# A change to a kernel

A Trainium2 kernel in raw Bass. Each change is traced through the code before it is run; then its result is given, and at the end why.

## The inputs

From the reference program:

~~~python
D_MODEL = 1024
BATCH = 1
SEQ = 512
DEPTH = 1
N_META = 16
HEAD_DIM = 64
SWA_Q_HEADS = D_MODEL // (2 * HEAD_DIM)
SWA_KV_HEADS = max(SWA_Q_HEADS // 4, 1)
SWA_GROUP = SWA_Q_HEADS // SWA_KV_HEADS
FOX_HEADS = D_MODEL // (2 * HEAD_DIM)
SWA_Q_W = SWA_Q_HEADS * HEAD_DIM
SWA_KV_W = SWA_KV_HEADS * HEAD_DIM
FOX_W = FOX_HEADS * HEAD_DIM
D_MIX = SWA_Q_W + FOX_W
OFF_QA = SWA_Q_W
OFF_KA = OFF_QA + SWA_KV_W
OFF_VA = OFF_KA + SWA_KV_W
OFF_QB = OFF_VA + FOX_W
OFF_KB = OFF_QB + FOX_W
OFF_VB = OFF_KB + FOX_W
D_PROJ = OFF_VB + FOX_HEADS
WINDOW = 128
BLOCK = 128
N_BUCKETS = 32
MAX_DISTANCE = 128
D_FF = -(-8 * D_MODEL // (3 * 256)) * 256
EPS = 1e-6
NEG_INF = -1e30
DEPTH_2 = 2
CONF_WIDTH = 512
CONF_KERNEL = 31
SC_WIDTH = 512
SC_KERNEL = 3
MLA_HEADS = 8
QK_NOPE = 64
QK_ROPE = 32
V_HEAD = 64
Q_LORA = 384
KV_LORA = 256
MLA_WIDTH = MLA_HEADS * V_HEAD
ROPE_THETA = 10000.0
Q_BLOCK = 128
N_BRANCH = 3
LN_EPS = 1e-5
RMS_EPS = 1e-6
ADA_SCALE = 0.5
def setup_inputs(seed=0):
    out = dict(first_inputs(seed))
    for name, value in second_inputs(seed + 1).items():
        if name != "x":
            out[name + "_2"] = value
    return out
def setup_inputs(seed=0):
    import zlib
    import numpy as np
    out = dict(_drawn_inputs(seed))
    spreads = {}
    factors = {'sinks': 8.0,
     'b_ada_2': 4.742,
     'conv_a_w_2': 3.335,
     'conv_a_b_2': 8.0,
     'ln_a_g_2': 8.0,
     'ln_a_b_2': 8.0,
     'w_a_out_2': 3.112,
     'q_norm_g_2': 8.0,
     'kv_norm_g_2': 8.0,
     'w_uq_2': 8.0,
     'w_ukv_2': 5.327,
     'w_c_out_2': 5.282}
    for name, (base, spread) in spreads.items():
        noise = np.random.default_rng([zlib.crc32(name.encode()), seed]).standard_normal(out[name].shape)
        drawn = base * np.exp(spread * noise) if base else spread * noise
        out[name] = __import__('jax').numpy.asarray(drawn.astype(out[name].dtype))
    for name, factor in factors.items():
        out[name] = (out[name] * factor).astype(out[name].dtype)
    return out
~~~

## The kernel

This version passes the check below. Parts that the changes do not touch are left out, as marked.

~~~python
import math
from contextlib import ExitStack
import numpy as np
import concourse.bass as bass
from concourse import mybir
ALU = mybir.AluOpType
ACT = mybir.ActivationFunctionType
AX = mybir.AxisListType
F32 = mybir.dt.float32
F32R = mybir.dt.float32r
I32 = mybir.dt.int32
P = 128
T = 512
NM = 16
D = 1024
KD = D // P
DH = 64
HEADS = 8
FF = 2816
KF = FF // P
NB = T // P
LAYERS = 2
# ... lines 23 to 26 left out
MLA_SCALE = (64 + 32) ** -0.5
# ... lines 28 to 31 left out
SLOT = 2048
NBUF = 3
# ... lines 34 to 38 left out
N_SLOTS = SLOTS1 + LAYERS * SLOTS2
ROW_W, ROW_M = 384, 272
ROW = ROW_W + ROW_M
# ... lines 42 to 44 left out
V_LAG, V_LAB = V_CAB + KC, V_CAB + 2 * KC
# ... lines 46 to 50 left out
KEYS = T + 3 * NM
# ... lines 52 to 56 left out
    def add(self, k=1):
        self.n += k
# ... lines 59 to 66 left out
class Chain:
    def __init__(self, eng, sem, base=0):
        self.eng, self.sem, self.base, self.n = eng, sem, base, 0
# ... lines 70 to 75 left out
    def link(self, ins):
        self.need(self.mark(ins))
# ... lines 78 to 86 left out
HC = T // 2
# ... lines 88 to 90 left out
FOX_BATCHES = BATCHES // 2
S_Q2, S_QA, S_OF, S_OW = 6, 7, 9, 11
# ... lines 93 to 98 stand in the diff
    n1 = KD * (Q2_TILES + QA_TILES)
    if i < n1:
        t = i // KD
        return t, i % KD, KD, S_Q2 + t // 2, t % 2
    t = (i - n1) // 4
    return Q2_TILES + QA_TILES + t, (i - n1) % 4, 4, S_OF + t // 4, t % 4
def tiles_ended(j):
    return [dense_step(i)[0] for i in range(dense_until(j - 1), dense_until(j))
            if dense_step(i)[1] == dense_step(i)[2] - 1]
# ... lines 108 to 110 left out
def batch_blocks(j):
    first = j // 2 % 2 == 0
# ... lines 113 to 117 left out
def batch_columns(j):
    first, second = batch_blocks(j)
# ... lines 120 to 122 left out
def batch_turned(j):
    first, second = batch_blocks(j)
# ... lines 125 to 129 left out
def program(nc, a, out):
    ctx = ExitStack()
    with ctx:
        base = (nc.sbuf_base + 31) // 32 * 32
        at = [base]
        def sb_at(name, shape, dt, offset):
            assert offset + 4 * int(np.prod(shape[1:])) <= nc.sbuf_usable_end // 32 * 32, name
            return nc.alloc_sbuf_tensor_at(name, shape, dt, offset=offset)
        def sb(name, shape, dt=F32, offset=None):
            if offset is not None:
                at[0] = offset
            t = sb_at(name, shape, dt, at[0])
            at[0] += (4 * int(np.prod(shape[1:])) + 31) // 32 * 32
            return t
        def sem(name):
            return ctx.enter_context(nc.semaphore(name))
        h = sb("h", [P, KD, T])
        o_xh = at[0]
        Xh1 = sb("Xh1", [P, KD, NM + T], F32R)
# ... lines 149 to 155 stand in the diff
        w_raw = sb("w_raw", [P, NBUF, SLOT])
        w_lo = sb_at("w_lo", [P, NBUF, SLOT], F32R, o_wlo)
        o_whi = at[0]
        w_hi = sb("w_hi", [P, NBUF, SLOT], F32R)
        ident = sb("ident", [P, P])
        ones = sb("ones", [P, P])
        mask = sb("mask", [P, NM + 384 + P])
        vec1 = sb("vec1", [P, 4 * KD])
        vec2 = sb("vec2", [P, LAYERS, NV2])
        ropec = sb("ropec", [P, 4])
        ada = sb("ada", [P, LAYERS * 24])
        eps = sb("eps", [P, 2])
        pos = sb_at("pos", [P, T], I32, at[0])
        rope_q = sb("rope_q", [P, T])
# ... lines 170 to 176 stand in the diff
        rinv = sb("rinv", [P, 4])
        esink = sb("esink", [P, 4])
        ada_sum = sb("ada_sum", [P, 2])
# ... lines 180 to 185 stand in the diff
        nsink = sb("nsink", [P, 8])
        tab = sb("tab", [33, 8])
# ... lines 188 to 191 left out
        R0 = at[0] = in_phase(at[0])
        o_qb = at[0]
        Qb = sb("Qb", [P, HEADS, T])
        Qa = sb("Qa", [P, 4, T])
        o_kb = at[0]
        Kb = sb("Kb", [P, HEADS, NM + T])
        o_ka = at[0]
        at[0] += 4 * KEYS
        V = sb("V", [P, NB, 640])
        Vm = sb("Vm", [P, 640])
        y1 = sb_at("y1", [P, KD, T], F32, o_qb)
# ... lines 203 to 215 left out
        o_end = at[0]
        brow = sb_at("brow", [P, 1, ROW], F32, o_qb)
        tabb_hi = sb("tabb_hi", [33, HEADS, REPS], F32R, offset=o_p)
        o_hot = at[0]
        onehot = sb("onehot", [33, ROW])
        onehot_r = sb_at("onehot_r", [33, ROW], F32R, o_hot)
        tabb_lo = sb("tabb_lo", [33, HEADS, REPS], F32R)
        assert at[0] <= o_end
# ... lines 224 to 230 stand in the diff
        fx = sb("fx", [P, NB + 1, 8])
        fa = sb("fa", [P, NB + 1, 8])
        ls = sb("ls", [P, NB + 1, 8])
        Ka = [sb_at("Ka0", [P, KEYS], F32, o_ka), sb("Ka1", [P, KEYS])]
        cum = sb("cum", [8, NM + T], offset=o_p + 10816)
        ncum = sb("ncum", [8, NM + T], offset=o_p + 10816 + 2112)
        sqm = sb_at("sqm", [P, KD, NM], F32, o_p + 10816)
# ... lines 238 to 251 left out
        o_yc = at[0]
        yc_h = sb("yc_h", [P, KC, T], F32R)
        yc_l = sb("yc_l", [P, KC, T], F32R)
        o_cg = at[0]
        cg = sb("cg", [P, KC, T])
        o_ain = at[0]
        ain = sb("ain", [P, KC, TAPS - 1 + T])
        o_ring = at[0] = in_phase(at[0])
        ag = sb("ag", [P, KC, T])
# ... lines 261 to 266 stand in the diff
        lat_l = sb("lat_l", [P, 5, T], F32R)
        krope = sb("krope", [P, 2, T])
        assert at[0] <= o_cg
        cacc = sb("cacc", [P, KC, T], offset=R0)
        o_bx = at[0]
        bx = sb("bx", [P, KC, CB - 1 + T])
        o_yb = at[0] = in_phase(at[0])
# ... lines 274 to 288 left out
        def bank(b, n=T, p0=0, p1=P, c0=0):
            return ps[p0:p1, b * T + c0:b * T + c0 + n]
        def vec(L, c):
            return vec2[:, bass.ds(L, 1), c]
        B_O, B_ST = 6, 7
        def sum_banks(L, c):
            return (3, 4) if c == 0 else (0, 1) if L + 1 < LAYERS else (2, 5)
        def spread_banks(L, c):
            return (B_O, B_ST) if c == 0 else (0, 1) if L + 1 < LAYERS else (3, 4)
        LAT_BANK = (2, 3, 4, 5, 0, 6)
        VC_BANK = (4, 5, 0, 1)
        consts_in = sem("consts_in")
# ... lines 301 to 306 stand in the diff
        w_landed = [sem(f"w_landed{i}") for i in range(NBUF)]
        w_hi_done = sem("w_hi_done")
        w_lo_done = sem("w_lo_done")
        tile_full = sem("tile_full")
        slot_done = sem("slot_done")
        bank_read = [sem("bank_read0"), sem("bank_read1")]
# ... lines 313 to 315 left out
        factor_done = sem("factor_done")
        r_spread = sem("r_spread")
# ... lines 318 to 322 left out
        r_copied = sem("r_copied")
# ... lines 324 to 328 left out
        t_ready = sem("t_ready")
        hi_done = sem("hi_done")
        lo_done = sem("lo_done")
# ... lines 332 to 334 left out
        meta_sq = sem("meta_sq")
        meta_sum = sem("meta_sum")
        meta_full = sem("meta_full")
        meta_rt = sem("meta_rt")
        wf_ready = sem("wf_ready")
# ... lines 340 to 348 left out
        va_copied = sem("va_copied")
        va_turned = sem("va_turned")
        v_read = sem("v_read")
        rows_out = sem("rows_out")
        pads_zero = sem("pads_zero")
# ... lines 354 to 403 left out
        scratch = nc.dram_tensor("bias_scratch", (HEADS, P * ROW + ROW), F32, kind="Internal").ap()
        block = ctx.enter_context(nc.Block())
        N_CONST = 6
        @block.sync
# ... lines 408 to 416 stand in the diff
            for c in range(2):
                for i in range(4):
                    sp.wait_ge(ln_out, KD * c + 2 * i + 2)
                    sp.dma_start(out[:, 2 * i:2 * i + 2, HC * c:HC * (c + 1)],
                                 h[:, 2 * i:2 * i + 2, HC * c:HC * (c + 1)]).then_inc(out_done, 16)
            sp.wait_ge(out_done, 128)
# ... lines 423 to 429 stand in the diff
                nc.gpsimd.memset(pad, 0.0).then_inc(pads_zero, 1)
            pool.wait_ge(x_in[3], 16)
            for dst, src in ((mask, "mask"), (vec2, "vec2"), (ropec, "ropec"), (cum_tri, "cum_tri")):
                view = dst[:, :, :] if len(dst.shape) == 3 else dst[:, :]
                pool.dma_start(view, a[src]).then_inc(consts_in, 16)
            pool.dma_start(bfb[:, :], a["b_forget"].partition_broadcast(P)).then_inc(consts_in, 16)
            pool.dma_start(sinkb[:, :], a["sinks"].partition_broadcast(P)).then_inc(consts_in, 16)
            pool.dma_start(pos[:, :], a["positions"].partition_broadcast(P)).then_inc(pos_in, 16)
            def add_up(n, norm, tiles):
# ... lines 439 to 442 left out
                pool.wait_ge(s0, c0)
                pool.wait_ge(s1, c1)
                nc.gpsimd.tensor_tensor(acc[:, :], first, second, ALU.add).then_inc(sq_added, 2)
# ... lines 446 to 458 left out
            def skew(dst, c0, n):
                src = scratch[:, c0:c0 + P * (ROW - 1)].rearrange("h (p r) -> p h r", r=ROW - 1)[:, :, 0:n]
# ... lines 461 to 504 left out
        def _(pe):
# ... lines 506 to 539 left out
            def token_sums(norm, n_added, late, b):
                pe.wait_ge(sq_added, n_added)
                if norm:
                    pe.wait_ge(rt_done, norm)
                for t in range(NB):
                    last = nc.tensor.matmul(bank(b, 1, c0=t), acc[:, t * P:(t + 1) * P], ones[:, 0:1], start=t == 0,
                                            stop=not late and t == NB - 1)
                for i in late:
                    pe.wait_ge(sq_ready, KD * norm + i + 1)
                    for t in range(NB):
                        last = nc.tensor.matmul(bank(b, 1, c0=t), sq[:, i % 2, t * P:(t + 1) * P], ones[:, 0:1],
                                                start=False, stop=i == KD - 1 and t == NB - 1)
                last.then_inc(sum_full, 1)
            def spread(n, b):
                pe.wait_ge(factor_done, n)
                for t in range(NB):
                    last = nc.tensor.matmul(bank(b, P, c0=P * t), ri[:, t:t + 1].to_broadcast([P, P]), ident[:, :],
                                            start=True, stop=True)
                last.then_inc(r_spread, 1)
# ... lines 559 to 566 left out
            HALF = (NM + T) // 2
# ... lines 568 to 570 left out
            def keys_tile(g, j):
                wait_fill(fills, j)
                for k in range(KD):
# ... lines 574 to 576 left out
                    for half in range(2):
                        last = mm3(bank(2 * j + half, HALF), whi, wlo, *joined(k, half), k == 0, k == KD - 1)
                last.then_inc(tile_full if j == 0 else slot_done, 1)
            pe.wait_ge(init_done, 1)
# ... lines 581 to 594 stand in the diff
            for k in range(KD):
                pe.wait_ge(lo_done, k + 1)
                split_ready(0, k // 2)
                for j in range(2):
                    whi, wlo = w(0, k * 2 * P + j * P)
                    for half in range(2):
                        n = HC if half else NM + HC
# ... lines 602 to 611 stand in the diff
            pe.wait_ge(va_copied, 1)
            for t in range(NB):
                nc.tensor.transpose(bank(4, P, c0=P * t), va[:, NM + t * P:NM + (t + 1) * P], ident[:, :])
            nc.tensor.transpose(bank(5, P, 0, NM), va[:, 0:NM], ident[:, :]).then_inc(va_turned, 1)
            split_ready(1)
            keys_tile(1, 0)
            pe.wait_ge(logits_read, 1)
# ... lines 619 to 674 left out
            def swa_scores(j):
                i, kv = (j - FOX_BATCHES) // 4, j % 2
# ... lines 677 to 705 left out
            def values(j):
# ... lines 707 to 709 left out
                first, second = batch_blocks(j)
# ... lines 711 to 936 left out
            for L in range(LAYERS):
# ... lines 938 to 1092 left out
                for c in range(2):
                    cs = slice(HC * c, HC * (c + 1))
                    for j in range(2):
# ... lines 1096 to 1108 left out
                        last.then_inc(slot_done if c == 1 and j == 1 else tile_full, 1)
# ... lines 1110 to 1116 left out
        def _(sc):
            def act_(o_, i_, f, **kw):
                return nc.scalar.activation(o_, i_, f, **kw)
# ... lines 1120 to 1126 stand in the diff
                last = act_(w_hi[:, g % NBUF, c], w_raw[:, g % NBUF, c], ACT.Copy)
                last.then_inc(w_hi_done, 4 if part is None else 1)
            def square(src, n, k, width=D):
                if not (isinstance(n, int) and n < 2):
                    sc.wait_ge(sq_added, n - 1)
                act_(sq[:, k % 2, :], src, ACT.Square, scale=width ** -0.5).then_inc(sq_ready, 1)
            def root(norm, e=0):
                sc.wait_ge(sum_full, norm + 1)
                act_(R[:, :], bank(B_ST), ACT.Sqrt, bias=eps[:, e:e + 1]).then_inc(rt_done, 1)
            def hi(dst, n, k, src=None):
                sc.wait_ge(t_ready, n + 1)
                act_(dst, tmp[:, k % 2, :] if src is None else src, ACT.Copy).then_inc(hi_done, 1)
            def full(tf, g, last):
                if last:
                    sc.wait_ge(slot_done, g + 1)
                else:
                    tf.add()
# ... lines 1144 to 1150 stand in the diff
            def bias_rows():
                sc.wait_ge(brow_full, 1)
                act_(brow[:, 0, 0:ROW_W], bank(4, ROW_W), ACT.Copy)
                act_(brow[:, 0, ROW_W:ROW], bank(5, ROW_M), ACT.Copy).then_inc(brow_done, 1)
            def token_root(norm, b):
                sc.wait_ge(sum_full, norm + 1)
# ... lines 1157 to 1237 stand in the diff
                sc.wait_ge(max_done, j + 1)
                if j >= 2:
                    sc.wait_ge(t_full, j - 1)
                if j >= FOX_BATCHES:
                    i = batch_head(j) - HEADS
                    hs = i // 2 + 4 * (i % 2)
                    act_(esink[:, k0:k0 + 2], nmax[:, k0:k0 + 2], ACT.Exp, bias=sinkb[:, hs:hs + 1]
                         ).then_inc(sink_done, 1)
                for i, (_, n, c0, r0) in enumerate(batch_columns(j)):
                    act_(Pr[:, j % 2, r0:r0 + n], ps[:, base + c0:base + c0 + n], ACT.Exp, scale=-1.0,
                         bias=nmax[:, k0 + i:k0 + i + 1], accum_out=rsum[:, k0 + i:k0 + i + 1]).then_inc(exp_done, 1)
            def turned_copy(j):
# ... lines 1250 to 1254 left out
                act_(PT[:, j % 2, 0:n], ps[:, c + 2 * P:c + 2 * P + n], ACT.Copy)
                act_(PTm[0:NM, j % 2, :], ps[0:NM, c:c + 2 * P], ACT.Copy).then_inc(pt_done, 1)
            def out_hi(i):
                sc.wait_ge(pv_done, 2 * (i + 1))
                if i == 4:
# ... lines 1260 to 1274 stand in the diff
            for j in range(BATCHES):
                if j % 2:
                    turned_copy(j)
                if j + 1 < BATCHES:
                    exps(j + 1)
# ... lines 1280 to 1286 stand in the diff
                    out_hi(j // 4 - 1)
            out_hi(7)
            act_(warm[:, :], eps[:, 0:1], ACT.Sqrt)
            for s in range(S_OW, S_GU):
                for j in range(4):
                    full(tf, s, j == 3)
# ... lines 1293 to 1300 left out
            for j in range(KD):
                sc.wait_ge(t_ready, KD + j + 1)
                act_(Xh[:, j, :], h[:, j, :], ACT.Identity, scale=vec1[:, 2 * KD + j:2 * KD + j + 1]
                     ).then_inc(hi_done, 1)
# ... lines 1305 to 1332 left out
            def down_square(j, c):
                cs = slice(HC * c, HC * (c + 1))
                if c == 0:
                    full(tf, SLOTS1 - 1, False)
                    src = bank(j, HC)
                else:
# ... lines 1339 to 1342 left out
                    src = y[:, j, cs]
# ... lines 1344 to 1386 left out
            for L in range(LAYERS):
# ... lines 1388 to 1507 left out
                for s in range(4):
# ... lines 1509 to 1516 left out
                    if s == 1:
# ... lines 1518 to 1520 left out
                        for t in range(KC):
                            sc.wait_ge(ln_mid, KC * L + (t + 1))
                            act_(cacc[:, t, :], cacc[:, t, :], ACT.Silu, scale=vec(L, V_LAG + t),
                                 bias=vec(L, V_LAB + t)).then_inc(ya_act, 1)
# ... lines 1525 to 1550 left out
                def half_x(j, c):
# ... lines 1552 to 1556 left out
                    else:
                        sc.wait_ge(x_norm, 2 * KD * (L + 1) + (KD * c + j + 1))
                        for dst in (Xf, Xh):
                            last = act_(dst[:, j, cs], h[:, j, cs], ACT.Identity, scale=lnp[:, 0, j:j + 1],
                                        bias=lnp[:, 1, j:j + 1])
# ... lines 1562 to 1594 left out
        def _(ve):
            own = Chain(ve, dve_own)
            def tt(o_, a_, b_, op):
                return nc.vector.tensor_tensor(o_, a_, b_, op)
            def ts(o_, a_, s1, s2, op0, op1=None):
                return nc.vector.tensor_scalar(o_, a_, s1, s2, op0, op1) if op1 is not None else \
                    nc.vector.tensor_scalar(o_, a_, s1, s2, op0)
            def stt(o_, a_, s_, b_, op0, op1):
                return nc.vector.scalar_tensor_tensor(o_, a_, s_, b_, op0, op1)
            def slot_lo(g, part=None):
                if g >= N_SLOTS:
                    return
                ve.wait_ge(w_hi_done, 4 * g + (4 if part is None else part + 1))
                c = slice(0, SLOT) if part is None else slice(part * SLOT // 4, (part + 1) * SLOT // 4)
                last = tt(w_lo[:, g % NBUF, c], w_raw[:, g % NBUF, c], w_hi[:, g % NBUF, c], ALU.subtract)
                last.then_inc(w_lo_done, 4 if part is None else 1)
            def rest(n, k, xh, xl, src=None):
                ve.wait_ge(hi_done, n + 1)
                tt(xl, tmp[:, k % 2, :] if src is None else src, xh, ALU.subtract).then_inc(lo_done, 1)
            def split(items, n0, k0):
                for i, (pre, _, _) in enumerate(items):
                    if not (isinstance(n0, int) and n0 + i < 2):
                        ve.wait_ge(lo_done, n0 + (i - 1))
                    pre(tmp[:, (k0 + i) % 2, :]).then_inc(t_ready, 1)
# ... lines 1619 to 1621 left out
            def split_input(pre, n0):
                for j in range(KD):
                    pre(Xf[:, j, :], j).then_inc(t_ready, 1)
                    if j:
                        rest(n0 + (j - 1), 0, Xh[:, j - 1, :], Xl[:, j - 1, :], src=Xf[:, j - 1, :])
                rest(n0 + (KD - 1), 0, Xh[:, KD - 1, :], Xl[:, KD - 1, :], src=Xf[:, KD - 1, :])
            def inv_root(norm):
                ve.wait_ge(rt_done, norm + 1)
                own.link(nc.vector.reciprocal(R[:, :], R[:, :]))
            def full(tf, g, last):
                if last:
                    ve.wait_ge(slot_done, g + 1)
                else:
# ... lines 1635 to 1640 stand in the diff
            nc.vector.memset(fx[:, NB, :], 0.0)
            ve.wait_ge(init_done, 1)
# ... lines 1643 to 1676 stand in the diff
            nc.vector.tensor_copy(onehot_r[:, :], onehot[:, :])
# ... lines 1678 to 1683 stand in the diff
            nc.vector.tensor_copy(Vm[0:NM, 0:P], bank(5, P, 0, NM)).then_inc(v_read, 1)
            ve.wait_ge(consts_in, 16 * N_CONST)
# ... lines 1686 to 1705 stand in the diff
            for part in (TWO_PI_1, TWO_PI_2, TWO_PI_3):
# ... lines 1707 to 1712 stand in the diff
            ts(ncum[:, 0:NM], cum[:, 0:NM], -1.0, None, ALU.mult).then_inc(cum_done, 1)
            ts(ncum[:, NM:NM + T], cum[:, NM:NM + T], -1.0, None, ALU.mult).then_inc(cum_done, 1)
# ... lines 1715 to 1728 stand in the diff
                ve.wait_ge(s_full, j + 1)
                for i, (b, n, c0, _) in enumerate(batch_columns(j)):
                    if j < FOX_BATCHES:
                        add, first = mask[:, 384 - P * b:384 - P * b + n], 3e38
                    else:
                        hd = batch_head(j) - HEADS
                        hs = hd // 2 + 4 * (hd % 2)
                        add, first = (bias1 if b else bias0)[:, hs, :], nsink[:, hs:hs + 1]
# ... lines 1737 to 1756 left out
            def out_lo(i):
                ve.wait_ge(o_hi, i + 1)
                tt(ol[i], bank(B_O + i % 2), oh[i], ALU.subtract).then_inc(o_lo, 1)
            maxima(0)
            for j in range(BATCHES):
                normed(j)
                if j + 1 == FOX_BATCHES:
                    ve.wait_ge(bias_in, 80)
# ... lines 1765 to 1770 stand in the diff
                    out_lo(j // 4 - 1)
            out_lo(7)
            def add_y_square(j):
                ve.wait_ge(sq_ready, KD + j + 1)
                if j == 1:
                    ve.wait_ge(sum_full, 1)
                    tt(acc[:, :], sq[:, 0, :], sq[:, 1, :], ALU.add).then_inc(sq_added, 2)
                else:
                    ve.wait_ge(sq_added, KD + j)
                    tt(acc[:, :], acc[:, :], sq[:, j % 2, :], ALU.add).then_inc(sq_added, 1)
            tf.n = TF1 - (2 * KD - 1) - KF - (S_GU - S_OW) * 3
            for s in range(S_OW, S_GU):
                for j in range(4):
                    full(tf, s, j == 3)
                    n = 4 * (s - S_OW) + j
                    tt(y1[:, n, :], bank(j), y1[:, n, :], ALU.add).then_inc(bank_read[j % 2], 1)
# ... lines 1787 to 1798 left out
            def add_square(j):
                ve.wait_ge(sq_ready, 2 * KD + j + 1)
                if j == 1:
                    tt(acc[:, :], sq[:, 0, :], sq[:, 1, :], ALU.add).then_inc(sq_added, 2)
                elif j > 1:
                    ve.wait_ge(sq_added, 2 * KD + j)
                    tt(acc[:, :], acc[:, :], sq[:, j % 2, :], ALU.add).then_inc(sq_added, 1)
            token_roots(1)
            ve.sem_inc(sq_added, 1)
            ve.wait_ge(r_spread, 2)
            for j in range(KD):
                own.link(stt(tmp[:, j % 2, :], y1[:, j, :], vec1[:, KD + j:KD + j + 1], bank(5), ALU.mult, ALU.mult))
                tt(h[:, j, :], h[:, j, :], tmp[:, j % 2, :], ALU.add).then_inc(t_ready, 1)
# ... lines 1812 to 1816 left out
            for part in range(2):
                slot_lo(S_GU + 2, part)
# ... lines 1819 to 1825 stand in the diff
                nc.vector.tensor_tensor_reduce(prod, ada_w[:, par, :], cact[:, :], 1.0, 0.0, ALU.mult, ALU.add,
# ... lines 1827 to 1829 left out
            def down_lo(q):
                for kk in range(2):
                    ve.wait_ge(ah_done, 2 * q + kk + 1)
                    r = 2 * (q % 2) + kk
                    tt(act_l[:, r, :], act[:, 2 * q + kk, :], act_h[:, r, :], ALU.subtract).then_inc(al_done, 1)
            for t in range(KF):
                full(tf, S_GU + t, False)
                b = 2 * (t % 2)
                tt(tmp[:, t % 2, :], bank(b), R[:, :], ALU.mult).then_inc(bank_read[0], 1)
# ... lines 1839 to 1952 left out
            for L in range(LAYERS):
                own = Chain(ve, dve_own, OWN1 + OWN2 * L)
# ... lines 1955 to 2315 left out
    qa, ka, va, qb, kb, vb = 0, 512, 640, 768, 1280, 1792
# ... lines 2317 to 2330 left out
        for half in range(2):
# ... lines 2332 to 2376 left out
        for half in range(2):
# ... lines 2378 to 2392 left out
    arrays["wf"] = _tile(x["w_in"][0], np.arange(2304, 2312))
# ... lines 2394 to 2419 left out
~~~

## The check

Each version is built for the chip and then run in the instruction-level simulator with its race detector on. The run must end, and the outputs must be finite and agree with the reference within bounds. A version can fail by a data race, a semaphore race, a deadlock, NaN or inf, wrong values, a read of memory that it has not written, or a refusal by the build. The simulator fills memory that was never written with NaN and refuses most reads of bytes that still belong to an earlier tile.

## Change 1, to the kernel above

~~~diff
--- before.py
+++ after.py
@@ -93,6 +93,7 @@
 Q2_TILES, QA_TILES, OF_TILES = 2, 4, 8
 DENSE_STEPS = KD * (Q2_TILES + QA_TILES) + 4 * OF_TILES
 FIRST_STEPS = 7
+WARM, SPREAD_K = 16, 6
 def dense_until(j):
     return FIRST_STEPS + -(-(j + 1) * (DENSE_STEPS - FIRST_STEPS) // BATCHES)
 def dense_step(i):
@@ -149,7 +150,6 @@
         Xh = sb_at("Xh", [P, KD, T], F32R, o_xh)
         o_xl = at[0]
         Xl1 = sb("Xl1", [P, KD, NM + T], F32R)
-        Xf1 = sb_at("Xf1", [P, KD, NM + T], F32, o_xl)
         Xl = sb_at("Xl", [P, KD, T], F32R, o_xl)
         Xf = sb_at("Xf", [P, KD, T], F32, o_xl)
         o_wlo = at[0]
@@ -170,7 +170,10 @@
         o_sq = at[0]
         sq = sb("sq", [P, 2, T])
         acc = sb("acc", [P, T])
-        R = sb("R", [P, T])
+        o_r = at[0]
+        R1 = sb("R1", [P, NM + T])
+        Rm = sb_at("Rm", [P, NM], F32, o_r)
+        R = sb_at("R", [P, T], F32, o_r + 4 * NM)
         tmp = sb("tmp", [P, 2, T])
         nmax = sb("nmax", [P, 4])
         rsum = sb("rsum", [P, 4])
@@ -180,6 +183,7 @@
         rs = sb("rs", [P, NB])
         ri = sb("ri", [P, NB])
         warm = sb("warm", [P, 1])
+        rim = sb("rim", [P, 1])
         lnp = sb("lnp", [P, 4, KD])
         bfb = sb("bfb", [P, 8])
         sinkb = sb("sinkb", [P, 8])
@@ -224,7 +228,6 @@
         cum_tri = sb("cum_tri", [P, NM + T], offset=o_end)
         metaT = sb("metaT", [P, KD, NM])
         accm = sb("accm", [P, NM])
-        Rm = sb("Rm", [P, NM])
         wf = sb("wf", [P, KD, 8])
         wf_hi = sb("wf_hi", [P, KD, 8], F32R)
         wf_lo = sb("wf_lo", [P, KD, 8], F32R)
@@ -261,6 +264,7 @@
         Qh, Ql, Kh, Kl = (sb_at(name, [P, T], F32R, o_ring + 4 * T * i)
                           for i, name in enumerate(("Qh", "Ql", "Kh", "Kl")))
         sig = sq[:, 0, :]
+        mg = tmp[:, 0, 0:KD * NM].rearrange("p (k t) -> p k t", k=KD)
         va = tmp[:, :, :].rearrange("p a n -> p (a n)")[:, 0:NM + T]
         lat = sb("lat", [P, 5, T], offset=o_ain)
         lat_h = sb("lat_h", [P, 5, T], F32R, offset=o_pc)
@@ -301,6 +305,10 @@
         tables_in = sem("tables_in")
         first_in = sem("first_in")
         meta_in = sem("meta_in")
+        vec_in = sem("vec_in")
+        wf_in = sem("wf_in")
+        meta_hi = sem("meta_hi")
+        w0_in = [sem(f"w0_in{i}") for i in range(4)]
         logits_full = sem("logits_full")
         logits_read = sem("logits_read")
         x_in = [sem(f"x_in{i}") for i in range(4)]
@@ -408,9 +416,11 @@
         def _(sp):
             for i in range(4):
                 sp.dma_start(h[:, 2 * i:2 * i + 2, :], a["xT"][:, 2 * i:2 * i + 2, :]).then_inc(x_in[i], 16)
+                c = slice(i * SLOT // 4, (i + 1) * SLOT // 4)
+                sp.dma_start(w_raw[:, 0, c], a["w"][0, :, c]).then_inc(w0_in[i], 16)
             def load(g):
                 sp.dma_start(w_raw[:, g % NBUF, :], a["w"][g, :, :]).then_inc(w_landed[g % NBUF], 16)
-            for g in range(N_SLOTS):
+            for g in range(1, N_SLOTS):
                 if g >= NBUF:
                     sp.wait_ge(slot_done, g - NBUF + 1)
                 load(g)
@@ -423,7 +433,6 @@
         @block.gpsimd
         def _(pool):
             pool.dma_start(ident[:, :], a["ident"]).then_inc(first_in, 16)
-            pool.dma_start(vec1[:, :], a["vec1"]).then_inc(first_in, 16)
             for i, pad in enumerate((Vm[:, :], PTm[:, :, :], Ka[0][DH:P, :], Ka[1][0:DH, :], Kb[DH:P, :, :])):
                 if i:
                     pool.wait_ge(pads_zero, i)
@@ -581,14 +590,7 @@
             def warm_up(n, b):
                 for _ in range(n):
                     nc.tensor.matmul(bank(b, P), ones[:, :], ones[:, :], start=True, stop=True)
-            warm_up(16, 4)
-            pe.wait_ge(meta_sum, 1)
-            nc.tensor.matmul(bank(B_O, NM), ones[:, :], accm[:, :], start=True, stop=True).then_inc(meta_full, 1)
-            warm_up(8, 4)
-            token_sums(0, KD, (), B_ST)
-            warm_up(2, 4)
-            spread(1, 5)
-            warm_up(6, 4)
+            warm_up(WARM, 4)
             fills = Fills()
             for b in range(2):
                 fills.take(b)
@@ -602,10 +604,19 @@
                         last = mm3(bank(2 * j + half, n), whi, wlo, *joined(k, half, NM + HC), k == 0, k == KD - 1)
                     if k == KD - 1:
                         last.then_inc(tile_full if j == 0 else slot_done, 1)
+                if k == 2:
+                    pe.wait_ge(meta_sum, 1)
+                    nc.tensor.matmul(bank(B_O, NM), ones[:, :], accm[:, :], start=True, stop=True)
+                    nc.tensor.matmul(bank(B_O, 1, 0, NM, c0=32), accm[:, :], ones[:, 0:1], start=True, stop=True
+                                     ).then_inc(meta_full, 1)
+            token_sums(0, KD, (), 4)
             pe.wait_ge(wf_split, 1)
             pe.wait_ge(meta_rt, 1)
             for half in range(2):
                 for k in range(KD):
+                    if half == 0 and k == SPREAD_K:
+                        pe.wait_ge(first_in, 16)
+                        spread(1, 5)
                     last = mm3(bank(B_O + half, HALF, 0, 8), wf_hi[:, k, :], wf_lo[:, k, :], *joined(k, half),
                                k == 0, k == KD - 1)
             last.then_inc(logits_full, 1)
@@ -1120,7 +1131,10 @@
             def slot_hi(g, part=None):
                 if g >= N_SLOTS:
                     return
-                sc.wait_ge(w_landed[g % NBUF], 16 * (g // NBUF + 1))
+                if g == 0:
+                    sc.wait_ge(w0_in[part], 16)
+                else:
+                    sc.wait_ge(w_landed[g % NBUF], 16 * (g // NBUF + (1 if g % NBUF else 0)))
                 if g >= NBUF:
                     sc.wait_ge(slot_done, g - NBUF + 1)
                 c = slice(0, SLOT) if part is None else slice(part * SLOT // 4, (part + 1) * SLOT // 4)
@@ -1144,7 +1158,8 @@
                     sc.wait_ge(tile_full, tf.val())
             tf = Tally()
             sc.dma_start(metaT[:, :, :], a["metaT"]).then_inc(meta_in, 16)
-            sc.dma_start(wf[:, :, :], a["wf"]).then_inc(meta_in, 16)
+            sc.dma_start(vec1[:, :], a["vec1"]).then_inc(vec_in, 16)
+            sc.dma_start(wf[:, :, :], a["wf"]).then_inc(wf_in, 16)
             sc.dma_start(tab[0:32, :], a["rel_bias"]).then_inc(tables_in, 16)
             sc.dma_start(tab[32:33, :], a["outside"]).then_inc(tables_in, 16)
             sc.dma_start(onehot[:, :], a["onehot"]).then_inc(tables_in, 16)
@@ -1157,81 +1172,51 @@
                 act_(rs[:, :], bank(b, NB), ACT.Sqrt, bias=eps[:, 0:1]).then_inc(rt_done, 1)
             sc.wait_ge(init_done, 1)
             act_(warm[:, :], eps[:, 0:1], ACT.Sqrt)
-            for j in range(KD):
+            sc.wait_ge(meta_in, 16)
+            act_(sqm[:, :, :], metaT[:, :, :], ACT.Square, scale=D ** -0.5).then_inc(meta_sq, 1)
+            sc.wait_ge(t_ready, KD)
+            act_(Xh1[:, :, 0:NM], mg, ACT.Copy).then_inc(meta_hi, 1)
+            sc.wait_ge(vec_in, 16)
+            def raw_hi(j):
                 sc.wait_ge(x_in[j // 2], 16)
+                act_(Xh1[:, j, NM:NM + T], h[:, j, :], ACT.Identity, scale=vec1[:, j:j + 1]).then_inc(hi_done, 1)
+            for q in range(4):
+                raw_hi(2 * q)
+                slot_hi(0, q)
+                raw_hi(2 * q + 1)
+                if q < 2:
+                    square(h[:, q, :], q, q)
+                if q == 2:
+                    sc.wait_ge(wf_in, 16)
+                    act_(wf_hi[:, :, :], wf[:, :, :], ACT.Copy).then_inc(wf_ready, 1)
+            sc.wait_ge(meta_full, 1)
+            act_(rim[0:NM, :], bank(B_O, 1, 0, NM, c0=32), ACT.Sqrt, bias=eps[0:NM, 0:1])
+            act_(Rm[:, :], bank(B_O, NM), ACT.Sqrt, bias=eps[:, 0:1]).then_inc(meta_rt, 1)
+            for j in range(2, KD):
                 square(h[:, j, :], j, j)
-                if j == 1:
-                    sc.wait_ge(meta_in, 32)
-                    act_(sqm[:, :, :], metaT[:, :, :], ACT.Square, scale=D ** -0.5).then_inc(meta_sq, 1)
-                    act_(wf_hi[:, :, :], wf[:, :, :], ACT.Copy).then_inc(wf_ready, 1)
-                if j == 5:
-                    sc.wait_ge(meta_full, 1)
-                    act_(Rm[:, :], bank(B_O, NM), ACT.Sqrt, bias=eps[:, 0:1]).then_inc(meta_rt, 1)
-            slot_hi(0, 0)
-            token_root(0, B_ST)
-            for part in range(1, 4):
-                slot_hi(0, part)
-            for j in range(KD):
-                hi(Xh1[:, j, :], j, j, Xf1[:, j, :])
             slot_hi(1)
-            HALF = (NM + T) // 2
-            full(tf, 0, False)
-            sc.wait_ge(pads_zero, 5)
-            for kv in range(2):
-                r = slice(DH * kv, DH * (kv + 1))
-                p0, p1 = r.start, r.stop
-                blocks = Ka[kv][r, 0:3 * (P + NM)].rearrange("p (b n) -> p b n", n=P + NM)
-                metas = bank(0, NM, p0, p1).rearrange("p (b n) -> p b n", b=1).to_broadcast([DH, 3, NM])
-                act_(blocks[:, :, P:P + NM], metas, ACT.Copy)
-                act_(blocks[:, 0:2, 0:P], bank(0, HC, p0, p1, NM).rearrange("p (b n) -> p b n", n=P), ACT.Copy)
-                act_(Ka[kv][r, 2 * (P + NM):3 * (P + NM) - NM], bank(1, P, p0, p1), ACT.Copy)
-                last = act_(Ka[kv][r, 3 * (P + NM):KEYS], bank(1, P, p0, p1, P), ACT.Copy)
-            last.then_inc(bank_read[0], 1)
-            full(tf, 0, True)
-            act_(va[:, 0:NM + HC], bank(2, NM + HC), ACT.Copy).then_inc(bank_read[1], 1)
-            act_(va[:, NM + HC:NM + T], bank(3, HC), ACT.Copy).then_inc(va_copied, 1)
+            token_root(0, 4)
             slot_hi(2)
-            sc.wait_ge(logits_full, 1)
-            act_(cum[:, 0:HALF], bank(B_O, HALF, 0, 8), ACT.Copy)
-            act_(cum[:, HALF:2 * HALF], bank(B_ST, HALF, 0, 8), ACT.Copy).then_inc(logits_read, 1)
-            def keys_read(s, j):
-                full(tf, s, j == 1)
-                for e in range(2):
-                    hd = 4 * (s - 1) + 2 * j + e
-                    for half in range(2):
-                        last = act_(Kb[0:DH, hd, HALF * half:HALF * (half + 1)],
-                                    bank(2 * j + half, HALF, DH * e, DH * (e + 1)), ACT.Copy)
-                last.then_inc(bank_read[j], 1)
+            sc.wait_ge(r_spread, 1)
+            act_(R[:, :], bank(5), ACT.Copy).then_inc(r_copied, 1)
+            tf.add(8 + (Q2_TILES + QA_TILES) // 2)
             bias_rows()
-            keys_read(1, 0)
             sc.wait_ge(f_biased, 2)
             act_(fa[:, :, :], fx[:, :, :], ACT.Abs).then_inc(act_own, 1)
             sc.wait_ge(act_own, 1)
             act_(fa[:, :, :], fa[:, :, :], ACT.Exp, scale=-1.0).then_inc(act_own, 1)
             sc.wait_ge(act_own, 2)
             act_(fa[:, :, :], fa[:, :, :], ACT.Ln, bias=ones[:, 0:1]).then_inc(f_log, 1)
-            keys_read(1, 1)
             slot_hi(3)
-            keys_read(2, 0)
-            keys_read(2, 1)
             slot_hi(4)
             slot_hi(5)
             sc.wait_ge(ang_done, 1)
             act_(rope_q[:, :], sq[:, 0, :], ACT.Sin).then_inc(rope_done, 1)
-            tf.add(NB)
             sc.wait_ge(slot_done, 5)
-            act_(Vm[0:NM, P:P + T], bank(4, T, 0, NM), ACT.Copy).then_inc(bank_read[0], 1)
-            def queries_read(hd0, b):
-                for e in range(2):
-                    last = act_(Qb[0:DH, hd0 + e, :], bank(b, T, DH * e, DH * (e + 1)), ACT.Copy, scale=-0.125)
-                last.then_inc(bank_read[b], 1)
+            sc.wait_ge(factor_done, 1)
+            act_(Vm[0:NM, P:P + T], bank(4, T, 0, NM), ACT.Identity, scale=rim[0:NM, 0:1]).then_inc(bank_read[0], 1)
             slot_hi(6)
-            sc.wait_ge(rows_out, 1)
-            for j in range(2):
-                full(tf, 5, j == 1)
-                queries_read(2 * j, j)
-                if j == 0:
-                    slot_hi(7)
+            slot_hi(7)
             def exps(j):
                 k0 = 2 * (j % 2)
                 base = 2 * T * (1 + j % 2)
@@ -1260,15 +1245,9 @@
                     sc.wait_ge(slot_done, S_OF)
                 act_(oh[i], bank(B_O + i % 2), ACT.Copy).then_inc(o_hi, 1)
             def dense_read(t):
-                last = t % 2 == 1 if t < Q2_TILES + QA_TILES else (t - Q2_TILES - QA_TILES) % 4 == 3
-                g = S_Q2 + t // 2 if t < Q2_TILES + QA_TILES else S_OF + (t - Q2_TILES - QA_TILES) // 4
-                full(tf, g, last)
-                if t < Q2_TILES:
-                    queries_read(4 + 2 * t, t % 2)
-                elif t < Q2_TILES + QA_TILES:
-                    act_(Qa[:, t - Q2_TILES, :], bank(t % 2), ACT.Copy, scale=-0.125).then_inc(bank_read[t % 2], 1)
-                else:
-                    act_(y1[:, t - Q2_TILES - QA_TILES, :], bank(t % 2), ACT.Copy).then_inc(bank_read[t % 2], 1)
+                last = (t - Q2_TILES - QA_TILES) % 4 == 3
+                full(tf, S_OF + (t - Q2_TILES - QA_TILES) // 4, last)
+                act_(y1[:, t - Q2_TILES - QA_TILES, :], bank(t % 2), ACT.Copy).then_inc(bank_read[t % 2], 1)
             sc.wait_ge(aug_in, 32)
             act_(warm[:, :], eps[:, 0:1], ACT.Exp)
             exps(0)
@@ -1280,7 +1259,8 @@
                 if j % 2 == 0:
                     turned_copy(j)
                 for t in tiles_ended(j):
-                    dense_read(t)
+                    if t >= Q2_TILES + QA_TILES:
+                        dense_read(t)
                 if j in SPLITS:
                     slot_hi(*SPLITS[j])
                 if j % 4 == 0 and j:
@@ -1635,6 +1615,7 @@
                     tf.add()
                     ve.wait_ge(tile_full, tf.val())
             tf = Tally()
+            HALF = (NM + T) // 2
             nc.vector.memset(eps[:, 0:1], 1e-6)
             nc.vector.memset(eps[:, 1:2], 1e-5)
             nc.vector.memset(ones[:, :], 1.0).then_inc(init_done, 1)
@@ -1643,34 +1624,41 @@
             def token_roots(norm):
                 ve.wait_ge(rt_done, norm + 1)
                 nc.vector.reciprocal(ri[:, :], rs[:, :]).then_inc(factor_done, 1)
-            for j in range(1, KD):
+            ve.wait_ge(vec_in, 16)
+            ve.wait_ge(meta_in, 16)
+            gains = vec1[:, 0:KD].rearrange("p (k t) -> p k t", t=1).to_broadcast([P, KD, NM])
+            tt(mg, metaT[:, :, :], gains, ALU.mult).then_inc(t_ready, KD)
+            ve.wait_ge(meta_sq, 1)
+            nc.vector.tensor_reduce(accm[:, :], sqm[:, :, :].rearrange("p k t -> p t k"), AX.X, ALU.add
+                                    ).then_inc(meta_sum, 1)
+            ve.wait_ge(meta_hi, 1)
+            tt(Xl1[:, :, 0:NM], mg, Xh1[:, :, 0:NM], ALU.subtract)
+            def raw_lo(j):
+                ve.wait_ge(hi_done, j + 1)
+                c = slice(NM, NM + T)
+                stt(Xl1[:, j, c], h[:, j, :], vec1[:, j:j + 1], Xh1[:, j, c], ALU.mult, ALU.subtract
+                    ).then_inc(lo_done, 1)
+            def add_x_square(j):
                 ve.wait_ge(sq_ready, j + 1)
                 if j == 1:
                     tt(acc[:, :], sq[:, 0, :], sq[:, 1, :], ALU.add).then_inc(sq_added, 2)
-                    ve.wait_ge(meta_sq, 1)
-                    nc.vector.tensor_reduce(accm[:, :], sqm[:, :, :].rearrange("p k t -> p t k"), AX.X, ALU.add
-                                            ).then_inc(meta_sum, 1)
                 else:
                     ve.wait_ge(sq_added, j)
                     tt(acc[:, :], acc[:, :], sq[:, j % 2, :], ALU.add).then_inc(sq_added, 1)
+            for q in range(4):
+                raw_lo(2 * q)
+                slot_lo(0, q)
+                raw_lo(2 * q + 1)
+                if q == 1:
+                    add_x_square(1)
             ve.wait_ge(wf_ready, 1)
             tt(wf_lo[:, :, :], wf[:, :, :], wf_hi[:, :, :], ALU.subtract).then_inc(wf_split, 1)
-            ve.wait_ge(first_in, 32)
             ve.wait_ge(meta_rt, 1)
+            nc.vector.reciprocal(rim[0:NM, :], rim[0:NM, :])
             own.link(nc.vector.reciprocal(Rm[:, :], Rm[:, :]))
-            for j in range(KD):
-                last = stt(Xf1[:, j, 0:NM], metaT[:, j, :], vec1[:, j:j + 1], Rm[:, :], ALU.mult, ALU.mult)
+            for j in range(2, KD):
+                add_x_square(j)
             token_roots(0)
-            for part in range(2):
-                slot_lo(0, part)
-            ve.wait_ge(r_spread, 1)
-            for j in range(KD):
-                stt(Xf1[:, j, NM:NM + T], h[:, j, :], vec1[:, j:j + 1], bank(5), ALU.mult, ALU.mult).then_inc(t_ready, 1)
-                if j:
-                    rest(j - 1, 0, Xh1[:, j - 1, :], Xl1[:, j - 1, :], src=Xf1[:, j - 1, :])
-                if 1 <= j < 3:
-                    slot_lo(0, j + 1)
-            rest(KD - 1, 0, Xh1[:, KD - 1, :], Xl1[:, KD - 1, :], src=Xf1[:, KD - 1, :])
             slot_lo(1)
             ve.wait_ge(tables_in, 16 * 3)
             own.link(ts(ntab[:, :], tab[:, :], -1.0, None, ALU.mult))
@@ -1678,6 +1666,51 @@
             wide = ntab[:, :].rearrange("p (h i) -> p h i", i=1).to_broadcast([33, HEADS, REPS])
             own.link(nc.vector.tensor_copy(tabb_hi[:, :, :], wide))
             tt(tabb_lo[:, :, :], wide, tabb_hi[:, :, :], ALU.subtract).then_inc(tabb_done, 1)
+            ve.wait_ge(r_copied, 1)
+            ve.wait_ge(slot_done, 1)
+            n = NM + HC
+            tt(va[:, 0:n], bank(2, n), R1[:, 0:n], ALU.mult).then_inc(bank_read[1], 1)
+            tt(va[:, n:NM + T], bank(3, HC), R1[:, n:NM + T], ALU.mult).then_inc(va_copied, 1)
+            full(tf, 0, False)
+            for kv in range(2):
+                r = slice(DH * kv, DH * (kv + 1))
+                def blocks(x, w_):
+                    return x.rearrange("p (b n) -> p b n", n=w_)
+                def thrice(x):
+                    return x.rearrange("p (b n) -> p b n", b=1).to_broadcast([DH, 3, NM])
+                first, rest_ = Ka[kv][r, 0:3 * (P + NM)], Ka[kv][r, KEYS - 2 * (P + NM):KEYS]
+                tt(blocks(first, P + NM)[:, :, P:P + NM], thrice(bank(0, NM, r.start, r.stop)), thrice(Rm[r, :]), ALU.mult)
+                tt(blocks(first, P + NM)[:, 0:2, 0:P], blocks(bank(0, HC, r.start, r.stop, NM), P),
+                   blocks(R[r, 0:HC], P), ALU.mult)
+                last = tt(blocks(rest_, P + NM)[:, :, NM:NM + P], blocks(bank(1, HC, r.start, r.stop), P),
+                          blocks(R[r, HC:T], P), ALU.mult)
+            last.then_inc(bank_read[0], 1)
+            ve.wait_ge(logits_full, 1)
+            tt(cum[:, 0:HALF], bank(B_O, HALF, 0, 8), R1[0:8, 0:HALF], ALU.mult)
+            tt(cum[:, HALF:2 * HALF], bank(B_ST, HALF, 0, 8), R1[0:8, HALF:2 * HALF], ALU.mult).then_inc(logits_read, 1)
+            def keys_read(s, j):
+                full(tf, s, j == 1)
+                for e in range(2):
+                    hd, r = 4 * (s - 1) + 2 * j + e, slice(DH * e, DH * (e + 1))
+                    for half in range(2):
+                        c = slice(HALF * half, HALF * (half + 1))
+                        last = tt(Kb[0:DH, hd, c], bank(2 * j + half, HALF, r.start, r.stop), R1[r, c], ALU.mult)
+                last.then_inc(bank_read[j], 1)
+            def queries_read(hd0, b):
+                for e in range(2):
+                    r = slice(DH * e, DH * (e + 1))
+                    last = stt(Qb[0:DH, hd0 + e, :], bank(b, T, r.start, r.stop), -0.125, R[r, :], ALU.mult, ALU.mult)
+                last.then_inc(bank_read[b], 1)
+            def queries_read_first(j):
+                full(tf, 5, j == 1)
+                queries_read(2 * j, j)
+            def dense_read(t):
+                full(tf, S_Q2 + t // 2, t % 2 == 1)
+                if t < Q2_TILES:
+                    queries_read(4 + 2 * t, t % 2)
+                else:
+                    stt(Qa[:, t - Q2_TILES, :], bank(t % 2), -0.125, R[:, :], ALU.mult, ALU.mult
+                        ).then_inc(bank_read[t % 2], 1)
             ve.wait_ge(va_turned, 1)
             ve.wait_ge(pads_zero, 5)
             nc.vector.tensor_copy(V[:, :, 0:P], bank(4).rearrange("p (k q) -> p k q", k=NB))
@@ -1686,20 +1719,23 @@
             ts(nsink[:, :], sinkb[:, :], -1.0, None, ALU.mult).then_inc(nsink_done, 1)
             slot_lo(2)
             nc.vector.memset(Kb[64:66, :, :], 1.0)
+            keys_read(1, 0)
             ve.wait_ge(f_full, 1)
             for t in range(NB):
                 last = tt(fx[:, t, :], bank(B_O, 8, c0=32 + 8 * t), bfb[:, :], ALU.add)
             last.then_inc(f_biased, 1)
             tt(fx[0:NM, NB, :], bank(B_O, 8, 0, NM, c0=32 + 8 * NB), bfb[0:NM, :], ALU.add).then_inc(f_biased, 1)
+            keys_read(1, 1)
             ve.wait_ge(f_log, 1)
             stt(ls[:, :, :], fx[:, :, :], 0.0, fa[:, :, :], ALU.min, ALU.subtract).then_inc(ls_done, 1)
             slot_lo(3)
+            keys_read(2, 0)
             slot_lo(4)
-            slot_lo(5)
+            keys_read(2, 1)
             ang, cnt = sq[:, 0, :], sq[:, 1, :]
             ve.wait_ge(pos_in, 16)
-            own.link(nc.vector.tensor_copy(R[:, :], pos[:, :]))
-            own.link(ts(ang, R[:, :], ropec[:, 0:1], None, ALU.mult))
+            own.link(nc.vector.tensor_copy(acc[:, :], pos[:, :]))
+            own.link(ts(ang, acc[:, :], ropec[:, 0:1], None, ALU.mult))
             own.link(ts(cnt, ang, 1.0 / (2 * math.pi), ropec[:, 1:2], ALU.mult, ALU.add))
             own.link(ts(cnt, cnt, ROUND, None, ALU.add))
             own.link(ts(cnt, cnt, -ROUND, None, ALU.add))
@@ -1707,6 +1743,7 @@
                 own.link(stt(ang, cnt, -part, ang, ALU.mult, ALU.add))
             own.link(ts(ang, ang, ropec[:, 2:3], 3.1415925, ALU.add, ALU.min))
             ts(ang, ang, -3.1415925, None, ALU.max).then_inc(ang_done, 1)
+            slot_lo(5)
             ve.wait_ge(cum_full, 1)
             nc.vector.tensor_copy(cum[:, 0:NM], bank(B_O, NM, 0, 8))
             own.link(nc.vector.tensor_copy(cum[:, NM:NM + T], bank(B_ST, T, 0, 8)))
@@ -1715,14 +1752,15 @@
             ve.wait_ge(rows_zero, 1)
             nc.vector.memset(Qb[64:66, :, :], 1.0).then_inc(rows_out, 1)
             for t in range(NB):
-                tf.add()
-                ve.wait_ge(tile_full, 1 + 3 + t)
-                nc.vector.tensor_copy(V[:, t, P:P + T], bank(t)).then_inc(v_read, 1)
+                full(tf, 4, False)
+                ts(V[:, t, P:P + T], bank(t), ri[:, t:t + 1], None, ALU.mult).then_inc(v_read, 1)
             ve.wait_ge(rope_done, 1)
             own.link(ts(rope_q[:, :], rope_q[:, :], ropec[:, 3:4], None, ALU.mult))
             nc.vector.memset(rope_q[0:DH, :], 1.0).then_inc(ada_done, 1)
             slot_lo(6)
+            queries_read_first(0)
             slot_lo(7)
+            queries_read_first(1)
             def maxima(j):
                 k0 = 2 * (j % 2)
                 base = 2 * T * (1 + j % 2)
@@ -1765,6 +1803,9 @@
                     ve.wait_ge(nsink_done, 1)
                 if j + 1 < BATCHES:
                     maxima(j + 1)
+                for t in tiles_ended(j):
+                    if t < Q2_TILES + QA_TILES:
+                        dense_read(t)
                 if j - 1 in SPLITS:
                     slot_lo(*SPLITS[j - 1])
                 if j % 4 == 1 and j > 4:
@@ -1819,7 +1860,7 @@
             token_roots(2)
             for part in range(2, 4):
                 slot_lo(S_GU + 2, part)
-            ve.wait_ge(r_copied, 1)
+            ve.wait_ge(r_copied, 2)
             def ada_column(t, half, par, prod):
                 ve.wait_ge(adaw_in[par], 16 * half + 16)
                 ve.wait_ge(ada_done, t + 1)
~~~

### Trace

1. Hunks in order.
- Constants WARM=16, SPREAD_K=6; Xf1 removed.
- R becomes R1 [P,528] with aliases Rm (first 16 columns) and R (next 512); rim [P,1] added; mg aliases tmp[:,0,0:128].
- New semaphores vec_in, wf_in, meta_hi, w0_in[0..3].
- SP: slot 0 loads in four quarters on w0_in; the load loop starts at g=1.
- Pool: vec1 load removed, so first_in tops out at 16.
- PE: meta matmuls move to k==2 (bank 6, columns 0..15 and 32); token_sums(0) to bank 4; spread(1,5) into the logits loop.
- ACT: slot_hi counts changed; new raw_hi; PSUM evacuations removed; R copied from bank 5; Vm scaled by rim.
- DVE: mg, raw_lo, evacuations scaled by R1; rope scratch moves to acc; r_copied wait 1 to 2.

2. w_landed. w_landed[0] now counts g=3,6,... The wait `16 * (g // NBUF + (1 if g % NBUF else 0))` gives g=1: 16, g=3: 16, g=4: 32, g=6: 32, matching the loads. slot_hi(0,q) always has a part, so w0_in[part] is valid. Each w0_in and x_in has one DMA; meta_in, vec_in, wf_in one each.

3. Start-up cycle? ACT waits t_ready>=8 from the DVE mg multiply (needs vec_in, meta_in only), increments meta_hi; DVE reduces accm after meta_sq, then waits meta_hi. ACT's raw_hi/slot_hi loop waits only on DMAs; square(0), square(1) have n<2 and no wait. PE at k==2 needs meta_sum, already given. ACT waits meta_full after the loop; PE reaches k=2 with lo_done>=3 and split_ready(0,1), supplied in DVE q=1. square(2) waits sq_added>=1, given as 2 at q==1; square(3) waits >=2; square(4) waits >=3 from add_x_square(2), which follows `wait_ge(meta_rt, 1)`, incremented before square(2). sq_added reaches 8 at j=7, token_sums runs, token_root(0,4), token_roots(0), factor_done=1, spread at k==6, r_spread, r_copied. slot_hi(2) before the R copy needs only w_landed[2]. No cycle is found. t_ready ends the phase at 8 as before.

4. Xl1 meta columns: `tt(Xl1[:, :, 0:NM], mg, ...)` carries no increment. PE reads after lo_done from a later DVE instruction, and the DVE queue is strict FIFO by the Trainium skill, PSUM — Partial Sum Buffer; the increment sits on a later engine instruction. Xh1 meta is covered by meta_hi. mg in tmp is overwritten by va on DVE far later, after r_copied waits; ACT's read of mg was acknowledged through meta_hi.

5. Banks. Bank 4: warm-up, then token_sums with start at t==0, columns 0..3; ACT reads; PE's va transposes wait va_copied, behind r_copied, behind token_root on ACT. Bank 5: spread writes, ACT copies to R, r_copied, va_copied, then the transpose into bank 5: ordered. Bank 6: two groups at columns 0..15 and 32, each start and stop, the second clears bits only; ACT reads both before meta_rt, and PE's logits wait meta_rt. The bias-row matmuls into banks 4 and 5 are left out. Spread inside the open bank-6 group touches bank 5 only.

6. Banks 0 and 1 on DVE: read after slot_done>=1 and tile_full>=1. The va reads of banks 2,3: bank_read[1] fires after bank 2 only, as before; bank 3 is covered by va_copied, which PE waits before keys_tile(1,0).

7. Ka layout. KEYS=560, rest_ = columns 272..559; blocks of 144, inner 16..143: columns 288..415 and 432..559. Old: 288..415 and 432..559. Equal. Metas at 128, 272, 416 unchanged. Scale columns: bank 0 offset 16 holds tokens 0..255, R[0:256]; bank 1 tokens 256..511. Correct.

8. Who else writes Ka, and is it ordered? The removed ACT block began with `sc.wait_ge(pads_zero, 5)` before writing Ka[kv]. The new DVE block writes Ka[0][0:64] and Ka[1][64:128] before `ve.wait_ge(pads_zero, 5)`, which comes later, after va_turned. Pool's memsets cover Ka[0][DH:P], Ka[1][0:DH], Kb[DH:P], Vm, PTm. kv=0 writes partitions 0..63 of Ka0 against pads on 64..127; kv=1 writes 64..127 of Ka1 against pads on 0..63. Disjoint partitions, so no byte is shared. keys_read writes Kb[0:DH] and is called after the pads wait; `memset(Kb[64:66])` also follows it. The suspicion closes on the partition ranges.

9. cum aliases sqm (both o_p+10816). The DVE write of cum follows the DVE reduce of sqm, which waited meta_sq; meta_sum was waited by PE, whose logits_full gates the write. Whether onehot, tabb_lo or cum overlap depends on REPS and left-out lines; tabb_lo is written just before on DVE, and cum at the same offset as in the old version, where it was gated by logits_full only.

10. rim. ACT writes rim by Sqrt with no increment of its own, followed by the Rm Sqrt carrying meta_rt; DVE then reads. DVE's reciprocal of rim has no increment; the next, on Rm, is linked on dve_own; ACT reads rim after `wait_ge(factor_done, 1)`, from a later DVE instruction. Ordered by queue position plus a later increment. Values: rim is 1/rms per meta token on partitions 0..15, matching Vm rows.

11. ri read by the V scaling: written by token_roots(0) on DVE, since passed through factor_done to PE and back through tile_full. Next write token_roots(1) is far later on DVE. Rm: linked. R: r_copied. R1 columns 0..527 are all written before the va multiply.

12. Tally. DVE: 1 (slot 0), keys (1,0) 2, (2,0) 3, V 4..7 (old formula 1+3+t = 4..7), queries_first(0) 8, dense tiles with even t: 9..11. ACT adds 8+3=11, then counts o-tiles. DVE's tf.n is reset absolutely later. Agreement.

13. Qb write against brow (alias at o_qb, 656 columns: Qb head 0 and part of head 1). The removed `sc.wait_ge(rows_out, 1)` preceded queries_read; on DVE the memset of Qb[64:66] follows `wait_ge(rows_zero, 1)` and queries_read comes after on the same queue. What rows_zero covers is left out; the memset of heads 0..7 already overlaps brow on partitions 64,65, so it must cover the brow DMA. Written partitions differ from the memset's.

14. In this phase bank_read[b] now has two incrementing engines; each increment likely depends on a PE fill which waited the previous read, provided Fills waits cumulatively; bank_read[0] from the Vm copy (ACT, after slot_done 5) and from queries_read_first(0) (DVE, after tile_full 8): the deciding PE wait before slot 5's fill is left out. If that fill of bank 0 waits only v_read, the two increments may be unordered, perhaps a semaphore race.

15. acc as rope scratch: last PE read is token_sums(0), ordered before through r_copied. Later add_y_square waits sum_full. ang in sq: ACT squares all acknowledged. Operands: one PSUM input per DVE instruction; stt has h and Xh1 from partition 0; outputs at partition 0 from inputs at 64 have one SBUF input. The second r_copied increment is left out; the wait of 2 matches one added.

16. No certain fault follows. The remaining risks are the two-engine bank_read[0] count (step 14) and increments riding on later instructions (steps 4, 10). The riskiest new access, the Ka writes ahead of the pads wait, is closed by the partition slices `Ka[0][DH:P, :], Ka[1][0:DH, :]`. The forecast is a pass.

Verdict before the run: it passes the check (chance of passing: 62 in 100).

### Result

The version read memory that it had not written, or went out of bounds.

~~~text
RuntimeError: Attempt to read data for sbuf tensor R1_70 (id: 27) accessed memory that's potentially conflicting with
  - Rm_71 (line 138, 
~~~

## Trying a fix

The message reports a read of sbuf tensor R1_70 (id 27) that touches bytes conflicting with Rm_71; "line 138" stands with Rm_71, and the message is cut there. The change allocates `R1` and then lays `Rm` over its columns 0 to 15 and `R` over columns 16 to 527 as separate tensors. ACT and the reciprocal write `Rm`, and ACT copies bank 5 into `R`; nothing writes through `R1`. The first read through it is `R1[:, 0:n]` in the `va` multiply, with n = 272, so its first 16 columns still belong to `Rm`. The other 256 belong to `R`, and the `cum` and `keys_read` multiplies repeat the slip. A repair must give the bytes one owner while keeping the joined row: `Rm` and `R` become slices of `R1`.

~~~diff
--- before.py
+++ after.py
@@ -171,8 +171,7 @@
         sq = sb("sq", [P, 2, T])
         acc = sb("acc", [P, T])
-        o_r = at[0]
         R1 = sb("R1", [P, NM + T])
-        Rm = sb_at("Rm", [P, NM], F32, o_r)
-        R = sb_at("R", [P, T], F32, o_r + 4 * NM)
+        Rm = R1[:, 0:NM]
+        R = R1[:, NM:NM + T]
         tmp = sb("tmp", [P, 2, T])
         nmax = sb("nmax", [P, 4])
~~~

Every access named `Rm`, `R` or `R1` now goes through the one tensor `R1`, so the `va`, `cum` and key multiplies read bytes their own tensor has written. Addresses and the space total stay the same, and `va` already shows that a slice can be sliced again. The added risk is a left-out use of `R` that needs a tensor rather than a slice. A hidden second fault is likelier: `bank_read[0]`, incremented by ACT and DVE, rests on left-out waits. Chance of passing: 70 in 100.

The patched version passed the check.

The run confirms that reads through `R1` were refused for ownership alone: the fault is gone and no other showed (the patched version was not run on a chip). The patch only quiets the check: addresses, instructions and waits are as before, and nothing of the change is given up. The forecast's doubts about a left-out use of `R` and about `bank_read[0]` did not come true in this run.

## Why change 1 failed

The rule that decides the case comes from the check: in most reads, bytes last written under one tensor may not be read under another that was allocated separately, whereas a slice counts as its tensor. Before the change `Rm` and `R` shared no bytes with each other, and each was read under the name that had written it. By the code only the checker objects: the bytes are the intended ones, ordered by `own.link` and `r_copied`.

The trace in hindsight. Step 11 went wrong: "R1 columns 0..527 are all written before the va multiply." That holds for the addresses, not for the tensor. The step checked order and assumed that a write to `Rm` or `R` counts as a write to `R1`. Step 1 prepared the error by calling them "aliases" in the same manner as `mg`, which is a true slice, `tmp[:, 0, 0:KD * NM]`, whereas `sb_at` calls `nc.alloc_sbuf_tensor_at` with a new name. A search of the diff for `R1` shows its allocation and reads, never a destination. Step 16 therefore named the wrong riskiest access. The other suspicion, two engines incrementing `bank_read[0]` (step 14), concerns lines that the patched version keeps unchanged, and its run reported no semaphore race. The counts in steps 2, 3, 7 and 12 recount correctly.

To carry over. When a change lays several separately allocated tensors over the same bytes, list the reads through each name and see that the bytes of each read were last written under that same name; the simulator accepts a slice of one tensor but refuses most reads through a separately allocated tensor of bytes last written under another name, however well ordered.
